# Transformer layer: sparse and biased attention, gated recurrence, mixture of experts

A Trainium2 kernel in raw Bass, and a series of changes to it. Each change is traced through the code, then its result is given.

SP streams weight chunks into a `ring` of seven slots, where ACT writes a rounded high part and DVE subtracts it in place to leave a low part, so that PE can multiply both parts. Chunks 0 to 11 are projections that land alternately in `psum` banks 0 to 1 and 2 to 3, and attention and recurrence steps run between them on banks 4 to 7. The up projections, the merge, the output projection and the router follow, and then a loop over expert items in which SP reloads gate, up and down weights into fixed homes. Ordering between engines is by hand-placed semaphores: `high_ready` and `low_ready` count parts, `half_used` passes ring halves from PE back to SP and `half_loaded` from SP to ACT, and `evacuated` frees the projection banks. In the expert loop `gu_used`, `down_used` and `y_mm` hold SP back until an item has finished with its weights.

## The inputs

The reference program's inputs, by name, type and shape:

~~~text
x: float32 [1, 256, 1024]
w_in: float32 [1, 1024, 5928]
w_up_a: float32 [1, 512, 1024]
w_up_b: float32 [1, 512, 1024]
w_out: float32 [1, 1024, 1024]
norm_mix: float32 [1, 1024]
norm_ffn: float32 [1, 1024]
norm_final: float32 [1024]
hgrn_norm: float32 [1, 4, 128]
lb_logits: float32 [2, 512]
rel_bias: float32 [32, 8]
w_router: float32 [1, 1024, 32]
b_router: float32 [1, 32]
w_gu: float32 [1, 32, 1024, 2048]
b_gu: float32 [1, 32, 2048]
w_down: float32 [1, 32, 1024, 1024]
b_down: float32 [1, 32, 1024]
~~~

## The kernel

This version passes the check below. Parts that the changes do not touch are left out, as marked.

~~~python
import math
from contextlib import ExitStack
import numpy as np
import concourse.bass as bass
from concourse import mybir
F32 = mybir.dt.float32
F32R = mybir.dt.float32r
I32 = mybir.dt.int32
U32 = mybir.dt.uint32
ALU = mybir.AluOpType
ACT = mybir.ActivationFunctionType
AX = mybir.AxisListType
P = 128
D, S = 1024, 256
NT = S // P
NJ = D // P
AH, AD = 8, 64
IH, ID = 8, 32
TOPK = min(256, S // 4)
BH, BD = 4, 128
NE, TOP_K, FF = 32, 4, 1024
BUCKETS, MAX_DIST = 32, 128
EPS = 1e-6
LIMIT, ALPHA = 7.0, 1.702
SLOTS = 64
MAX_ITEMS = NE + S * TOP_K // SLOTS
TAB = 64
NONCAUSAL = -3.0e38
TAKEN = -3.3e38
DROPPED = -1.0e30
PITCH = S + P - 1
SHIFTS = 32
IN_COLS = {"iq": 1536, "aq": 0, "ak": 512, "av": 1024, "bq": 1832, "bf": 2344, "bi": 2856,
           "bg": 3368, "ga0": 3880, "ga1": 4392, "gb0": 4904, "gb1": 5416}
ORDER = ["iq", "aq", "ak", "av", "bq", "bf", "bi", "bg", "ga0", "ga1", "gb0", "gb1"]
IDX_W = IH * ID + IH + ID
RING = 6
SLOTS_IN_RING = 7
CHUNK = 4096
HALF = CHUNK // 2
N_PRE = len(ORDER) + 4
RAW = 3
SPLIT = 6
UP_A, UP_B, OUT0, OUT1 = range(len(ORDER), N_PRE)
LEVELS = 7
def slot_of(chunk):
    if chunk == 0:
        return SLOTS_IN_RING - 1
    if chunk < SPLIT:
        return chunk % RAW
    if chunk < OUT0:
        return chunk % 2
    return RAW - 1 if chunk == OUT0 else RING - 1
def turn_of(chunk):
    return sum(slot_of(n) == slot_of(chunk) for n in range(SPLIT) if n <= chunk)
def half_turn(chunk):
    return (chunk - SPLIT) // 2 + 1
def parts_before(chunk):
    return chunk - 1 if chunk <= SPLIT else SPLIT - 1 + 2 * (chunk - SPLIT)
def high_slot(chunk):
    return RAW + slot_of(chunk)
GU_HOME = [[6, 9, 0, 8], [4, 7, 2, 5]]
DOWN_HOME = [[3, 1], [10, 1]]
AHEAD = 16
def t5_bucket(dist):
    exact = BUCKETS // 2
    if dist < exact:
        return max(dist, 0)
    return min(exact + int(math.log(dist / exact) / math.log(MAX_DIST / exact) * (BUCKETS - exact)),
               BUCKETS - 1)
def shape_constants():
    i = np.arange(P)
    cols = np.full((P, 1), -0.5, np.float32)
    consts = np.concatenate([
        np.eye(P), i[:, None] < i[None, :], np.ones((P, P)),
        np.where(i[None, :] <= i[:, None], 0.0, NONCAUSAL),
        np.broadcast_to(np.arange(S + SLOTS), (P, S + SLOTS)), cols,
        i[:, None] % NE == np.arange(NE)[None, :]], axis=1).astype(np.float32)
# ... lines 79 to 88 left out
def build(nc, x, w_in, w_up_a, w_up_b, w_out, norm_mix, norm_ffn, norm_final, hgrn_norm, lb_logits,
          rel_bias, w_router, b_router, w_gu, b_gu, w_down, b_down, consts, levels, onehot, out):
    ctx = ExitStack()
    with ctx:
        def sb(name, words, dt=F32, parts=P):
            return ctx.enter_context(nc.sbuf_tensor(name, [parts, words], dt))
        def sem(name):
            return ctx.enter_context(nc.semaphore(name))
        with ExitStack() as views:
            def rounded(name, words):
                return views.enter_context(nc.sbuf_tensor(name, [P, words], F32R))
# ... lines 100 to 103 left out
        ring = ctx.enter_context(nc.sbuf_tensor("ring", [P, SLOTS_IN_RING, CHUNK], F32))
# ... lines 105 to 125 left out
        psum = ctx.enter_context(nc.psum_tensor("psum", [P, 8, 512], F32))
        rel_rows = nc.dram_tensor("rel_rows", (AH, SHIFTS, PITCH + 1), F32)
        def banks(a, b):
            return psum[:, a:b, :].rearrange("p b n -> p (b n)")
# ... lines 130 to 177 left out
        def take(n):
            at[0] += n
            return tiny[:, at[0] - n:at[0]]
# ... lines 181 to 225 left out
        y_a_low_ready, y_b_high_ready, y_b_low_ready = (
            sem("y_a_low_ready"), sem("y_b_high_ready"), sem("y_b_low_ready"))
        evacuated = [sem("evacuated0"), sem("evacuated1")]
        rel_done, rel_row_ready = sem("rel_done"), sem("rel_row_ready")
        sig_ready = sem("sig_ready")
# ... lines 231 to 247 left out
        h2_ready, h2T_mm, router_mm, router_max, router_exp, sel_ready, pos_mm = (
            sem(n) for n in ("h2_ready", "h2T_mm", "router_mm", "router_max",
                             "router_exp", "sel_ready", "pos_mm"))
        table_ready, n_trips_ready = sem("table_ready"), sem("n_trips_ready")
        h2_ready_act, wr_ready, pick0_ready = sem("h2_ready_act"), sem("wr_ready"), sem("pick0_ready")
        xg_mm, xg_rows_ready, gates_ready, gatesT_mm, gatesT_ready = (
            sem(n) for n in ("xg_mm", "xg_rows_ready", "gates_ready", "gatesT_mm", "gatesT_ready"))
        pick_ready, comb_ready, gate_ready, act_ready = (
            sem(n) for n in ("pick_ready", "comb_ready", "gate_ready", "act_ready"))
        sigm_ready, xg_ready, actT_ready, combT_ready, y_ready = (
            sem(n) for n in ("sigm_ready", "xg_ready", "actT_ready", "combT_ready", "y_ready"))
        gather_mm, actT_mm, combT_mm, y_mm, all_mm = (
            sem(n) for n in ("gather_mm", "actT_mm", "combT_mm", "y_mm", "all_mm"))
        moe_dve, gate_mm = sem("moe_dve"), sem("gate_mm")
        final_ss, final_rs, out_ready, out_stored = (
            sem(n) for n in ("final_ss", "final_rs", "out_ready", "out_stored"))
        out_ready_act, gained = sem("out_ready_act"), sem("gained")
        w_in_v = w_in[0].rearrange("(p j) n -> p j n", j=NJ)
        up_v = [w[0].rearrange("(m p) n -> p m n", p=P) for w in (w_up_a, w_up_b)]
        out_v = w_out[0].rearrange("(m p) n -> p m n", p=P)
        gu_v = w_gu[0].rearrange("e (p j) n -> e p j n", j=NJ)
        down_v = w_down[0].rearrange("e (p m) n -> e p m n", m=NJ)
        def slot_in(n):
            w = IDX_W if n == 0 else 512
            return ring[:, slot_of(n), 0:NJ * w].rearrange("p (j n) -> p j n", j=NJ)
        def split_parts(n, form):
            return [slot_r[s][:, :].rearrange(form[0], **form[1]) for s in (high_slot(n), slot_of(n))]
        IN_FORM = ("p (j n) -> p j n", {"j": NJ})
        UP_FORM = ("p (m n) -> p m n", {"m": 4})
        def slot4(s):
            return homes[s].rearrange("p (m n) -> p m n", m=4)
        def slot_gu(p, c, b, half):
            return homes[GU_HOME[p][c]].rearrange("p (j b m h q) -> p j b h m q", j=2, b=2, h=2, q=4)[:, :, b, half]
        block = ctx.enter_context(nc.Block())
        @block.sync
        def _(sp):
            for r in range(NT):
                sp.dma_start(xr[:, r, :], x[0, r * P:(r + 1) * P, :]).then_inc(x_in[r], 16)
            for n in range(SPLIT):
# ... lines 287 to 307 left out
                if n == RAW + 2:
                    sp.wait_ge(w_used[GU_HOME[0][0]], 1)
                    src = gu_v[0:1, :, 0:2, :].rearrange("e p j n -> (e p) j n")
                    sp.dma_start(homes[GU_HOME[0][0]].rearrange("p (j n) -> p j n", j=2), src).then_inc(gu_loaded[0][0], 16)
                c0 = IN_COLS[ORDER[n]]
                w = IDX_W if n == 0 else 512
                sp.dma_start(slot_in(n), w_in_v[:, :, c0:c0 + w]).then_inc(w_loaded[s], 16)
            for n in range(SPLIT, OUT0):
                s = slot_of(n)
                for half in range(2):
                    if n < SPLIT + 2:
                        sp.wait_ge(w_used[s], turn_of(n))
                    else:
                        sp.wait_ge(half_used[s][half], half_turn(n) - 1)
                    if n < len(ORDER):
                        c0, j0 = IN_COLS[ORDER[n]], 4 * half
                        sp.dma_start(slot_in(n)[:, j0:j0 + 4, :], w_in_v[:, j0:j0 + 4, c0:c0 + 512]).then_inc(
                            half_loaded[s][half], 16)
# ... lines 326 to 334 left out
            def load_gu(e, p, c):
                src = gu_v[bass.ds(e, 1), :, 2 * c:2 * c + 2, :].rearrange("e p j n -> (e p) j n")
                sp.dma_start(homes[GU_HOME[p][c]].rearrange("p (j n) -> p j n", j=2), src).then_inc(gu_loaded[p][c], 16)
            def load_down(e, p, c):
                src = down_v[bass.ds(e, 1), :, 4 * c:4 * c + 4, :].rearrange("e p m n -> (e p) m n")
                sp.dma_start(slot4(DOWN_HOME[p][c]), src).then_inc(down1_loaded if c else down0_loaded[p], 16)
# ... lines 341 to 343 left out
            load_gu(0, 0, 2)
            sp.wait_ge(yb_ready, 1)
            load_gu(0, 0, 3)
            load_down(0, 0, 0)
            sp.wait_ge(merge_mm, NJ // 2)
            load_down(0, 0, 1)
            load_gu(1, 1, 0)
            load_down(1, 1, 0)
            sp.wait_ge(merge_ready, NJ // 2)
            load_gu(1, 1, 1)
            sp.wait_ge(w_used[slot_of(OUT0)], turn_of(SPLIT - 1) + 1)
            load_gu(1, 1, 2)
            sp.wait_ge(out_mm, 2 * NT)
            load_gu(1, 1, 3)
            def reload_gu(e, p, used):
                for c in range(4):
                    sp.wait_ge(gu_used[p][c], used)
                    load_gu(e, p, c)
            def reload_down0(e, p, used):
                sp.wait_ge(down_used, used)
                load_down(e, p, 0)
            def reload_down1(e, p, used):
                sp.wait_ge(y_mm, used + 1)
                load_down(e, p, 1)
            with sp.Fori(0, AHEAD // 2) as t:
                for p in range(2):
                    reload_gu(t * 2 + (p + 2), p, t + 1)
                    reload_down0(t * 2 + (p + 2), p, t * 2 + (p + 1))
                    reload_down1(t * 2 + (p + 1), p, t * 2 + (p + 1))
            reload_down1(AHEAD + 1, 1, AHEAD + 1)
            sp.wait_ge(table_ready, 1)
            n_trips = sp.value_load(table[0:1, 2 * TAB:2 * TAB + 1], min_val=NE // 2, max_val=MAX_ITEMS // 2)
            with sp.Fori(AHEAD // 2 + 1, n_trips) as t:
                for p in range(2):
                    e = sp.value_load(table[0:1, bass.ds(t * 2 + p, 1)], min_val=0, max_val=NE - 1)
                    reload_gu(e, p, t)
                    reload_down0(e, p, t * 2 + (p - 1))
                    reload_down1(e, p, t * 2 + p)
            for r in range(NT):
                sp.wait_ge(out_ready, r + 1)
                sp.dma_start(out[0, r * P:(r + 1) * P, 0:512], out_sb[:, r, 0:512]).then_inc(out_stored, 16)
            sp.wait_ge(out_stored, 32 * NT)
        @block.tensor
        def _(pe):
            mm = nc.tensor.matmul
            def transposes(src, bank0, done):
                for r in range(NT):
                    if r:
                        keep_warm(4, 7)
                    pe.wait_ge(*src(r))
                    dst = banks(bank0 + 2 * r, bank0 + 2 * r + 2).rearrange("p (j t) -> p j t", j=NJ)
# ... lines 395 to 397 left out
            def low_part(n, half=0):
                pe.wait_ge(low_ready, parts_before(n) + half + 1)
            def keep_warm(n, bank):
                for _ in range(n):
                    mm(psum[:, bank, 0:P], ident, ident, start=True, stop=True, skip_group_check=True)
# ... lines 403 to 443 left out
            def rows_tok(n, half):
# ... lines 445 to 457 left out
                return last
            def project(n, half):
                if half == 0 or n >= SPLIT:
                    pe.wait_ge(high_ready, parts_before(n) + half + 1)
                if half == 0 and n >= 2:
                    pe.wait_ge(evacuated[n % 2], n // 2)
                if n < SPLIT:
                    last = half_tok(n, half) if ORDER[n] == "av" else half_T(n, half)
                    if half:
                        last.then_inc(w_used[slot_of(n)], 1)
                else:
                    last = rows_tok(n, half) if ORDER[n] == "bi" else rows_T(n, half)
                    last.then_inc(half_used[slot_of(n)][half], 1)
            pe.wait_ge(cell_zero, 1)
# ... lines 472 to 499 left out
            def logits(r):
                keys = (r + 1) * P
                for m in range(4):
                    for a in range(2):
                        rows = slice(a * AD, (a + 1) * AD)
                        dst = banks(4, 8)[:, (4 * a + m) * keys:(4 * a + m + 1) * keys]
                        last = mm(dst, qT[rows, m, r * P:(r + 1) * P], kT[rows, m, 0:keys], start=True, stop=True)
                last.then_inc(logits_mm, 1)
            def probs_T(rnd):
                dst = banks(4, 6).rearrange("p (g q) -> p g q", q=P)
                for g in range(8):
                    src = probs[0][:, g, :] if rnd == 2 else \
                        probs[1][:, 4 * rnd + g // 2, (g % 2) * P:(g % 2 + 1) * P]
                    last = nc.tensor.transpose(dst[:, g, :], src, ident)
                last.then_inc(probsT_mm, 1)
# ... lines 515 to 523 left out
            def diagonal():
                dst = banks(6, 8).rearrange("p (g t) -> p g t", t=P)
                for g in range(BH * NT):
                    cols = slice(g * P, (g + 1) * P)
                    last = mm(dst[:, g, :], hk[:, cols], hq[:, cols], start=True, stop=True)
                last.then_inc(diag_mm, 1)
# ... lines 530 to 541 left out
            pe.wait_ge(hT_low_ready, NT)
            project(1, 0)
            pe.wait_ge(wT_ready, 1)
            for r in range(NT):
                last = nc.tensor.transpose(psum[:, 4, r * IH:(r + 1) * IH], wT[:, r * P:(r + 1) * P],
                                           ident[96:96 + IH, 96:96 + IH])
            last.then_inc(wT_mm, 1)
            project(1, 1)
            pe.wait_ge(evacuated[0], 1)
            scores(1)
            project(2, 0)
            project(2, 1)
            pe.wait_ge(relu_ready, 1)
            scores(0)
            for n in (3, 4, 5):
                project(n, 0)
                project(n, 1)
            pe.wait_ge(relu_ready, 2)
            pe.wait_ge(evacuated[1], 1)
            pe.wait_ge(evacuated[0], 2)
            logits(1)
            project(6, 0)
            pe.wait_ge(logits_ready, 1)
            logits(0)
            project(6, 1)
            pe.wait_ge(hgrn_ready, 1)
            diagonal()
            project(7, 0)
            level(0)
            project(7, 1)
            level(1)
            pe.wait_ge(probs_ready, 1)
            pe.wait_ge(logits_ready, 2)
            probs_T(0)
            project(8, 0)
            level(2)
            pe.wait_ge(probsT_ready, 1)
            probs_T(1)
            project(8, 1)
            level(3)
            pe.wait_ge(probs_ready, 2)
            pe.wait_ge(probsT_ready, 2)
            probs_T(2)
            project(9, 0)
            level(4)
            pe.wait_ge(probsT_ready, 3)
            pe.wait_ge(evacuated[1], 2)
            values()
            project(9, 1)
            level(5)
            project(10, 0)
            level(6)
            project(10, 1)
            level(7)
            project(11, 0)
            pe.wait_ge(mix_ready, 1)
            pe.wait_ge(evacuated[0], 4)
            for h in range(BH):
                cols = slice(h * P, (h + 1) * P)
# ... lines 601 to 603 left out
            last.then_inc(o_mm, 1)
            project(11, 1)
            def up(n, m, y_high, y_low):
                high, low = split_parts(n, UP_FORM)
                dst = psum[:, m // 2, (m % 2) * S:(m % 2 + 1) * S]
                cols = slice(m * P, (m + 1) * P)
                tok = [slice(k * S, (k + 1) * S) for k in range(4)]
                for k in range(4):
                    mm(dst, high[:, k, cols], y_high[:, tok[k]], start=(k == 0), stop=False)
                    mm(dst, high[:, k, cols], y_low[:, tok[k]], start=False, stop=False)
                for k in range(4):
                    last = mm(dst, low[:, k, cols], y_high[:, tok[k]], start=False, stop=(k == 3))
                return last
            pe.wait_ge(o_normed, 1)
            ob = hq.rearrange("p (r h e) -> p r h e", r=NT, h=BH)
            dst = banks(6, 8).rearrange("p (h t) -> p h t", h=BH)
            for h in range(BH):
                for r in range(NT):
                    last = nc.tensor.transpose(dst[:, h, r * P:(r + 1) * P], ob[:, r, h, :], ident)
            last.then_inc(yb_mm, 1)
            pe.wait_ge(ya_ready, 1)
            pe.wait_ge(y_a_low_ready, 1)
            pe.wait_ge(high_ready, parts_before(UP_A) + 2)
            low_part(UP_A, 1)
            pe.wait_ge(evacuated[0], len(ORDER) // 2)
            pe.wait_ge(evacuated[1], len(ORDER) // 2)
            for m in range(NJ):
                last = up(UP_A, m, y_a_high, y_a_low)
                if m % 2 and m < NJ - 1:
                    last.then_inc(up_a_mm, 1)
            last.then_inc(half_used[slot_of(UP_A)][1], 1)
            pe.wait_ge(y_b_high_ready, 1)
            pe.wait_ge(y_b_low_ready, 1)
            pe.wait_ge(high_ready, parts_before(UP_B) + 2)
            low_part(UP_B, 1)
            for m in range(NJ):
                if m % 2 == 0:
                    pe.wait_ge(up_a_ready, m // 2 + 1)
                last = up(UP_B, m, y_b_high, y_b_low)
                if m % 2:
                    last.then_inc(merge_mm, 1)
            pe.wait_ge(x_high_ready, 2)
# ... lines 646 to 654 left out
            def h2_transposes(r):
                dst = banks(2 * r, 2 * r + 2).rearrange("p (j t) -> p j t", j=NJ)
                for j in range(NJ):
                    if j == 0:
                        pe.wait_ge(h2_ready_act, r + 1)
                    if j % 4 == 0:
                        pe.wait_ge(h2_ready, 2 * r + j // 4 + 1)
                    last = nc.tensor.transpose(dst[:, j, :], h2[:, r, j, :], ident)
                    if j % 4 == 3:
                        last.then_inc(h2T_mm, 1)
            def router(r):
                pe.wait_ge(wr_ready, 1)
                for j in range(NJ):
                    if j % 4 == 0:
                        pe.wait_ge(h2T_ready_act if j else h2T_ready, r + 1)
                    last = mm(psum[:, 2 * r, 0:NE], h2T[:, j, r * P:(r + 1) * P],
                              wr_sb[:, j * NE:(j + 1) * NE], start=(j == 0), stop=(j == NJ - 1))
                last.then_inc(router_mm, 1)
            for r, half in halves:
                for m in range(NJ):
                    s = slot_of(len(ORDER) + 2 + m // 4)
                    if (r, half) == halves[0]:
                        if m % 4 == 0:
                            pe.wait_ge(w_loaded[s], 16 * (turn_of(SPLIT - 1) + 1 if m == 0 else 1))
                        if m % 2 == 0:
                            pe.wait_ge(merge_ready, m // 2 + 1)
                    last = mm(psum[:, 4 + 2 * r + half, :], mergedT[:, m, r * P:(r + 1) * P],
                              slot4(s)[:, m % 4, half * 512:(half + 1) * 512],
                              start=False, stop=(m == NJ - 1), skip_group_check=True)
                    if (r, half) == halves[-1] and m == 3:
                        last.then_inc(w_used[s], 1)
                last.then_inc(out_mm, 1)
                if (r, half) == halves[-2]:
                    h2_transposes(0)
            router(0)
            h2_transposes(1)
            keep_warm(2, 1)
            router(1)
            keep_warm(6, 3)
            pe.wait_ge(sel_ready, NT)
            mm(psum[:, 1, 0:3 * NE], before, sel_pad, start=True, stop=False, skip_group_check=True)
            mm(psum[:, 1, NE:3 * NE], ones, sel[:, 0, :].unsqueeze(1).broadcast_to([P, 2, NE]), start=False, stop=False,
               skip_group_check=True)
            mm(psum[:, 1, 2 * NE:3 * NE], ones, sel[:, 1, :], start=False, stop=True,
               skip_group_check=True).then_inc(pos_mm, 1)
            keep_warm(3, 3)
            def gather(r):
                for half in range(2):
                    last = mm(psum[half * 64:half * 64 + 64, 3, :], pick[:, r, :],
                              h2[:, r, 4 * half:4 * half + 4, :].rearrange("p j q -> p (j q)"),
                              start=(r == 0), stop=(r == NT - 1), skip_group_check=True)
                if r == NT - 1:
                    last.then_inc(xg_mm, 1)
            def gather_T():
                for c in range(4):
                    last = nc.tensor.transpose(psum[:, 3, c * P:(c + 1) * P], xg_sb[:, c * P:(c + 1) * P], ident)
                last.then_inc(gather_mm, 1)
            def combine(r, half):
                rows = slice(half * SLOTS, (half + 1) * SLOTS)
                return mm(psum[:, 4 + 2 * r + half, :], combT_sb[rows, r * P:(r + 1) * P], y_sb[rows, :],
                          start=False, stop=True, skip_group_check=True)
            pe.wait_ge(pick0_ready, 1)
            gather(0)
            pe.wait_ge(pick_ready, 1)
            gather(1)
            keep_warm(2, 0)
            pe.wait_ge(n_trips_ready, 1)
            n_trips = pe.value_load(table[0:1, 2 * TAB:2 * TAB + 1], min_val=NE // 2, max_val=MAX_ITEMS // 2)
            pe.wait_ge(xg_rows_ready, 1)
            gather_T()
            keep_warm(2, 0)
            pe.wait_ge(moe_bias_in, 128)
            def item(t, p):
                i = t * 2 + p
                pe.wait_ge(xg_ready, i + 1)
                for c in range(4):
                    pe.wait_ge(gu_loaded[p][c], t * 16 + 16)
                    for b in range(2):
# ... lines 733 to 751 left out
                for r, half in halves:
                    combine(r, half)
                pe.wait_ge(pick_ready, i + 2)
                gather(0)
                pe.wait_ge(act_ready, i + 1)
# ... lines 757 to 780 left out
                last.then_inc(y_mm, 1)
            with pe.Fori(0, n_trips) as t:
                item(t, 0)
                item(t, 1)
# ... lines 785 to 799 left out
        def _(act):
# ... lines 801 to 808 left out
            for r in range(NT):
                act.wait_ge(x_in[r], 16)
                f(junk, xr[:, r, :], ACT.Square, accum_out=ss[:, r:r + 1]).then_inc(squares, 1)
                act.wait_ge(squares, r + 1)
            def take_high(n, half=0):
                s = slot_of(n)
                if n < SPLIT:
                    act.wait_ge(w_loaded[s], 16 * turn_of(n))
                    f(slot_r[high_slot(n)][:, :], ring[:, s, :], ACT.Copy).then_inc(high_ready, 1)
                else:
                    act.wait_ge(half_loaded[s][half], 16 * half_turn(n))
                    words = slice(half * HALF, (half + 1) * HALF)
                    f(slot_r[high_slot(n)][:, words], ring[:, s, words], ACT.Copy).then_inc(high_ready, 1)
# ... lines 822 to 826 left out
            f(tiny_lb, tiny_lb, ACT.Exp).then_inc(lb_exp, 1)
            take_high(1)
            def chunk_done(n):
                if n < SPLIT:
                    act.wait_ge(w_used[slot_of(n)], turn_of(n))
                else:
                    act.wait_ge(half_used[slot_of(n)][1], half_turn(n))
            def proj(n):
                return banks(2 * (n % 2), 2 * (n % 2) + 2)
            take_high(2)
            take_high(3)
            chunk_done(1)
            f(qk_region[:, 0:1024], proj(1), ACT.Copy).then_inc(evacuated[1], 1)
            act.wait_ge(score_mm, 1)
            f(work[:, :], banks(4, 8), ACT.Relu, scale=ID ** -0.5).then_inc(relu_ready, 1)
            take_high(4)
            chunk_done(2)
            f(kT, proj(2).rearrange("p (m t) -> p m t", m=4), ACT.Copy).then_inc(evacuated[0], 1)
            act.wait_ge(score_mm, 2)
            f(work0[:, :].rearrange("p (g k) -> p g k", g=4), psum[:, 4:8, 0:2 * P], ACT.Relu,
              scale=ID ** -0.5).then_inc(relu_ready, 1)
            take_high(5)
            chunk_done(3)
            f(va_region[:, :], proj(3), ACT.Copy).then_inc(evacuated[1], 1)
            take_high(6, 0)
            take_high(6, 1)
            chunk_done(4)
            f(hq, proj(4), ACT.Sigmoid).then_inc(sig_ready, 1)
            take_high(7, 0)
            take_high(7, 1)
            chunk_done(5)
            f(hf, proj(5), ACT.Sigmoid).then_inc(evacuated[1], 1)
            for n, r in enumerate((1, 0)):
                act.wait_ge(max_ready, n + 1)
                for h in range(AH):
                    last = f(probs[r][:, h, :], probs[r][:, h, :], ACT.Exp, bias=row_max[r][:, h:h + 1],
                             accum_out=den[r][:, h:h + 1])
                last.then_inc(exp_ready, 1)
            chunk_done(6)
            f(vb_region, proj(6), ACT.Copy).then_inc(evacuated[0], 1)
            take_high(8, 0)
            take_high(8, 1)
            def copy_probsT(rnd):
                act.wait_ge(probsT_mm, rnd + 1)
                src = banks(4, 6).rearrange("p (h s q) -> p h s q", h=4, s=2)
                f(pT0[:, 4 * rnd:4 * rnd + 4, P:S], src[:, :, 0, :], ACT.Copy)
                f(pT1[:, 4 * rnd:4 * rnd + 4, :], src[:, :, 1, :], ACT.Copy).then_inc(probsT_ready, 1)
            chunk_done(7)
            f(silu_g, proj(7), ACT.Sigmoid).then_inc(sig_ready, 1)
            copy_probsT(0)
            take_high(9, 0)
            take_high(9, 1)
            copy_probsT(1)
            for r in range(NT):
                act.dma_start(work[:, r * D:(r + 1) * D], x[0, r * P:(r + 1) * P, :]).then_inc(x_back, 16)
            chunk_done(8)
            f(sig_a[:, 0:1024], proj(8), ACT.Sigmoid).then_inc(evacuated[0], 1)
            act.wait_ge(probsT_mm, 3)
            f(pT0[:, :, 0:P], banks(4, 6).rearrange("p (h q) -> p h q", h=AH), ACT.Copy).then_inc(probsT_ready, 1)
            take_high(10, 0)
            take_high(10, 1)
            act.wait_ge(ya_mm, 1)
            f(y_a_high, banks(4, 6), ACT.Copy).then_inc(ya_ready, 1)
            act.dma_start(g_ffn, norm_ffn[0].rearrange("(p j) -> p j", j=NJ)).then_inc(ffn_gain_in, 16)
            chunk_done(9)
            f(sig_a[:, 1024:2048], proj(9), ACT.Sigmoid).then_inc(evacuated[1], 1)
            take_high(11, 0)
            take_high(11, 1)
            chunk_done(10)
            f(sig_b[:, 0:1024], proj(10), ACT.Sigmoid).then_inc(evacuated[0], 1)
            take_high(12, 0)
            take_high(12, 1)
            act.wait_ge(o_mm, 1)
            f(hk, banks(6, 8), ACT.Square).then_inc(o_squared, 1)
            act.dma_start(wr_sb, w_router[0].rearrange("(p j) e -> p (j e)", j=NJ)).then_inc(router_w_in, 16)
            take_high(13, 0)
            chunk_done(11)
            f(sig_b[:, 1024:2048], proj(11), ACT.Sigmoid).then_inc(evacuated[1], 1)
            take_high(13, 1)
            act.wait_ge(yb_ready, 1)
            f(y_b_high, hf, ACT.Copy).then_inc(y_b_high_ready, 1)
            f(ident_r, ident, ACT.Copy).then_inc(x_high_ready, 1)
            act.wait_ge(x_back, 32)
            f(x_high, work[:, :], ACT.Copy).then_inc(x_high_ready, 1)
            act.wait_ge(y_mm, 1)
            for g in range(4):
                rows = slice(g * NE, (g + 1) * NE)
                act.dma_start(bias_gu[rows, :], b_gu[0][:, (g // 2) * FF:(g // 2 + 1) * FF]).then_inc(moe_bias_in, 16)
                act.dma_start(bias_dn[rows, :], b_down[0][:, (g % 2) * 512:(g % 2 + 1) * 512]).then_inc(moe_bias_in, 16)
            def copy_h2T(r):
                act.wait_ge(h2T_mm, 2 * r + 2)
                f(h2T[:, 4:8, r * P:(r + 1) * P], psum[:, 2 * r + 1, :].rearrange("p (j t) -> p j t", j=4),
                  ACT.Copy).then_inc(h2T_ready_act, 1)
            for n in range(2 * NT):
                if n == 2 * NT - 1:
                    copy_h2T(0)
# ... lines 923 to 945 left out
            def item(i):
# ... lines 947 to 955 left out
                f(y_sb, psum[:, 2, :], ACT.Copy).then_inc(y_ready, 1)
            with act.Fori(0, n_trips) as t:
                item(t * 2)
                item(t * 2 + 1)
# ... lines 960 to 970 left out
        def _(dve):
            v = nc.vector
            steps = [0]
            def link(ins):
                steps[0] += 1
                ins.then_inc(dve_step, 1)
                dve.wait_ge(dve_step, steps[0])
            def bc(ap, shape):
                return ap.broadcast_to(shape)
# ... lines 980 to 994 left out
            for r in range(NT):
                dve.wait_ge(hT_high_ready, r + 1)
                cols = slice(r * P, (r + 1) * P)
                v.tensor_tensor(hT_low[:, :, cols], hT[:, :, cols], hT_high[:, :, cols].bitcast(F32),
                                ALU.subtract).then_inc(hT_low_ready, 1)
            def take_low(n, half=0):
                dve.wait_ge(high_ready, parts_before(n) + half + 1)
                words = slice(0, CHUNK) if n < SPLIT else slice(half * HALF, (half + 1) * HALF)
                v.tensor_tensor(slot_r[slot_of(n)][:, words], ring[:, slot_of(n), words],
                                slot_r[high_slot(n)][:, words].bitcast(F32), ALU.subtract).then_inc(low_ready, 1)
            take_low(1)
            dve.wait_ge(lb_exp, 1)
            link(v.tensor_tensor(lbm, lb0, lb1, ALU.add))
# ... lines 1008 to 1010 left out
            def proj(n):
                return banks(2 * (n % 2), 2 * (n % 2) + 2)
# ... lines 1013 to 1017 left out
            def top_keys(n, r, sc, relu, between=None):
                dve.wait_ge(relu_ready, n)
                link(v.tensor_scalar(sc, relu[:, 0, :], w_idx[:, r, 0:1], None, ALU.mult))
                for at in range(1, IH):
                    h = 4 * (at % 2) + at // 2
                    link(v.scalar_tensor_tensor(sc, relu[:, at, :], w_idx[:, r, h:h + 1], sc, ALU.mult, ALU.add))
                own = sc[:, r * P:(r + 1) * P]
                link(v.tensor_tensor(own, own, noncausal, ALU.add))
                for k in range(TOPK // 8):
                    if k == 5 and between:
                        take_low(between)
                    link(v.max(top8, sc))
                    link(v.match_replace(sc, top8, sc, TAKEN))
                link(v.tensor_scalar(sc, sc, TAKEN, DROPPED, ALU.not_equal, ALU.mult))
                v.tensor_tensor(own, own, noncausal, ALU.add).then_inc(masks_ready, 1)
            take_low(2)
            dve.wait_ge(wT_mm, 1)
            v.tensor_scalar(w_idx, psum[:, 4, 0:NT * IH].rearrange("p (r h) -> p r h", r=NT), IH ** -0.5, None,
                            ALU.mult).then_inc(evacuated[0], 1)
            dve.wait_ge(evacuated[0], 1)
            take_low(3)
            top_keys(1, 1, score1, relu1, between=4)
            take_low(5)
            top_keys(2, 0, score0, relu0)
            dve.wait_ge(sig_ready, 1)
            v.scalar_tensor_tensor(hq, proj(4), BD ** -0.5, hq, ALU.mult, ALU.mult).then_inc(evacuated[0], 1)
            take_low(6, 0)
            take_low(6, 1)
            def biased_logits(n, r, bias):
                dve.wait_ge(logits_mm, n + 1)
                dve.wait_ge(bias_ready, n + 1)
                keys = (r + 1) * P
                v.scalar_tensor_tensor(probs[r], banks(4, 8)[:, 0:AH * keys].rearrange("p (h s) -> p h s", h=AH),
                                       AD ** -0.5, bias, ALU.mult, ALU.add).then_inc(logits_ready, 1)
            def row_maxima(n, r):
                dve.wait_ge(logits_ready, n + 1)
                link(v.tensor_reduce(row_max[r], probs[r], AX.X, ALU.max))
                v.tensor_scalar(row_max[r], row_max[r], -1.0, None, ALU.mult).then_inc(max_ready, 1)
            biased_logits(0, 1, bias1)
            take_low(7, 0)
            take_low(7, 1)
            dve.wait_ge(evacuated[1], 3)
            for h in range(BH):
                fh = hf[:, h * S:(h + 1) * S]
# ... lines 1062 to 1071 left out
            v.tensor_tensor(hq, hq, hf, ALU.mult).then_inc(level_ready, 1)
            take_low(8, 0)
            dve.wait_ge(level_ready, 1)
            offset = [0]
# ... lines 1076 to 1099 left out
            def normalise(n, r):
                keys = (r + 1) * P
                dve.wait_ge(exp_ready, n)
                link(v.reciprocal(den[r], den[r]))
                v.tensor_tensor(probs[r], probs[r], bc(den[r].unsqueeze(2), [P, AH, keys]),
                                ALU.mult).then_inc(probs_ready, 1)
            products = next_level(0, products)
            normalise(1, 1)
            take_low(8, 1)
            products = next_level(1, products)
            dve.wait_ge(sig_ready, 2)
            v.tensor_tensor(silu_g, proj(7), silu_g, ALU.mult).then_inc(evacuated[1], 1)
            take_low(9, 0)
            normalise(2, 0)
            products = next_level(2, products)
            take_low(9, 1)
            products = next_level(3, products)
            take_low(10, 0)
            products = next_level(4, products)
            take_low(10, 1)
            products = next_level(5, products)
            dve.wait_ge(ya_ready, 1)
            v.tensor_tensor(y_a_low, banks(4, 6), y_a_high.bitcast(F32), ALU.subtract).then_inc(y_a_low_ready, 1)
            take_low(11, 0)
            products = next_level(6, products)
            take_low(11, 1)
            next_level(7, products)
            take_low(12, 0)
            take_low(12, 1)
            dve.wait_ge(o_squared, 1)
            v.tensor_reduce(o_ss, hk.rearrange("p (g e) -> p g e", e=BD), AX.X, ALU.add).then_inc(o_squares, 1)
            dve.wait_ge(o_rs_ready, 1)
            o3 = hq.rearrange("p (g e) -> p g e", e=BD)
            v.tensor_tensor(o3, banks(6, 8).rearrange("p (g e) -> p g e", e=BD),
                            bc(o_rs.unsqueeze(2), [P, NT * BH, BD]), ALU.mult).then_inc(o_normed, 1)
            take_low(13, 0)
            take_low(13, 1)
            dve.wait_ge(yb_mm, 1)
            for h in range(BH):
                cols = slice(h * S, (h + 1) * S)
                last = v.scalar_tensor_tensor(hf[:, cols], banks(6, 8)[:, cols], g_hgrn[:, h:h + 1], silu_g[:, cols],
                                              ALU.mult, ALU.mult)
            last.then_inc(yb_ready, 1)
            dve.wait_ge(y_b_high_ready, 1)
            v.tensor_tensor(y_b_low, hf, y_b_high.bitcast(F32), ALU.subtract).then_inc(y_b_low_ready, 1)
            for n in range(2):
                dve.wait_ge(evacuated[n], len(ORDER) // 2)
            for b in range(NJ // 2):
                cols = slice(b * 512, (b + 1) * 512)
                if b < NJ // 2 - 1:
                    dve.wait_ge(up_a_mm, b + 1)
                else:
                    dve.wait_ge(half_used[slot_of(UP_A)][1], half_turn(UP_A))
                v.tensor_tensor(sig_a[:, cols], psum[:, b, :], sig_a[:, cols], ALU.mult).then_inc(up_a_ready, 1)
            dve.wait_ge(up_a_ready, NJ // 2)
            for b in range(NJ // 2):
                cols = slice(b * 512, (b + 1) * 512)
                dve.wait_ge(merge_mm, b + 1)
                if b:
                    dve.wait_ge(merge_ready, b)
                link(v.tensor_tensor(merge_b, psum[:, b, :], sig_b[:, cols], ALU.mult))
                v.tensor_tensor(hT_region[:, cols], merge_b, sig_a[:, cols], ALU.add).then_inc(merge_ready, 1)
            dve.wait_ge(ffn_gain_in, 16)
            dve.wait_ge(router_w_in, 16)
            wr3 = wr_sb.rearrange("p (j e) -> p j e", j=NJ)
            v.tensor_tensor(wr3, wr3, bc(g_ffn.unsqueeze(2), [P, NJ, NE]), ALU.mult).then_inc(wr_ready, 1)
            def route(r):
                dve.wait_ge(router_mm, r + 1)
                dve.wait_ge(rs_ready, NT + r + 1)
# ... lines 1169 to 1180 left out
            def rows_out(r):
                dve.wait_ge(out_mm, 2 * r + 2)
                stream = psum[:, 5 + 2 * r, :].rearrange("p (q j) -> p j q", j=NJ)
                for tiles in (slice(0, 4), slice(4, 8)):
                    v.tensor_copy(h2[:, r, tiles, 64:128], stream[:, tiles]).then_inc(h2_ready, 1)
            def copy_h2T(r):
                dve.wait_ge(h2T_mm, 2 * r + 1)
                v.tensor_copy(h2T[:, 0:4, r * P:(r + 1) * P],
                              psum[:, 2 * r, :].rearrange("p (j t) -> p j t", j=4)).then_inc(h2T_ready, 1)
# ... lines 1190 to 1199 left out
            def first_pick(r):
                return v.tensor_scalar(pick[:, r, :], iota[:, 0:SLOTS], pos[:, r, 0:1], rs[:, r:r + 1], ALU.is_equal,
                                       ALU.mult)
            first_pick(0).then_inc(pick0_ready, 1)
            first_pick(1).then_inc(pick_ready, 1)
            counts = psum[:, 1, 2 * NE:3 * NE]
            link(v.tensor_scalar(n_over, counts, float(SLOTS), None, ALU.is_gt))
# ... lines 1207 to 1214 left out
            def rows_to_columns(n):
                dve.wait_ge(gather_mm, n)
                v.tensor_tensor(xgT_sb.rearrange("p (c h s) -> p c h s", c=4, h=2),
                                psum[:, 3, :].rearrange("p (c h s) -> p c h s", c=4, h=2),
                                bc(g_rows.unsqueeze(3), [P, 4, 2, SLOTS]), ALU.mult).then_inc(xg_ready, 1)
# ... lines 1220 to 1245 left out
            def item(t, p):
# ... lines 1247 to 1250 left out
                for r in range(NT):
                    last = v.tensor_scalar(pick[:, r, :], iota[:, bass.ds(s0_next, SLOTS)],
                                           pos[:, r, bass.ds(e_next, 1)], rs[:, r:r + 1], ALU.is_equal, ALU.mult)
                last.then_inc(pick_ready, 1)
                e = dve.value_load(table[0:1, bass.ds(i, 1)], min_val=0, max_val=NE - 1)
                s0 = dve.value_load(table[0:1, bass.ds(i + TAB, 1)], min_val=0, max_val=S)
# ... lines 1257 to 1272 left out
                rows_to_columns(i + 2)
            with dve.Fori(0, n_trips) as t:
                item(t, 0)
                item(t, 1)
# ... lines 1277 to 1293 left out
            def root(dst, src, width, n, done):
                g.tensor_scalar(src, src, 1.0 / width, EPS, ALU.mult, ALU.add).then_inc(pool_step, 1)
                steps[0] += 1
                pool.wait_ge(pool_step, steps[0])
                g.tensor_tensor(dst, src, minus_half.broadcast_to([P, n]), ALU.pow).then_inc(done, 1)
# ... lines 1299 to 1315 left out
            def mean_root(r, done):
                g.tensor_scalar(ms[:, 2 * r:2 * r + 1], ms[:, 2 * r:2 * r + 1], ms[:, 2 * r + 1:2 * r + 2], EPS,
                                ALU.add, ALU.add).then_inc(pool_step, 1)
                steps[0] += 1
                pool.wait_ge(pool_step, steps[0])
                g.tensor_tensor(rs[:, r:r + 1], ms[:, 2 * r:2 * r + 1], minus_half, ALU.pow).then_inc(done, 1)
# ... lines 1322 to 1327 left out
INPUTS = ["x", "w_in", "w_up_a", "w_up_b", "w_out", "norm_mix", "norm_ffn", "norm_final", "hgrn_norm",
          "lb_logits", "rel_bias", "w_router", "b_router", "w_gu", "b_gu", "w_down", "b_down"]
def kernel(**inputs):
    import concourse.bacc as bacc
    from concourse.bass_utils import run_bass_kernel_spmd as run
    nc = bacc.Bacc("TRN2", target_bir_lowering=False, num_devices=1, dynamic_dma_scratch_size=1024)
    arrays = {f"in_{n}": np.ascontiguousarray(inputs[n]) for n in INPUTS}
# ... lines 1335 to 1341 left out
    args = [nc.dram_tensor(n, a.shape, mybir.dt.from_np(a.dtype), kind="ExternalInput").ap()
            for n, a in arrays.items()]
    out = nc.dram_tensor("out_y", inputs["x"].shape, F32, kind="ExternalOutput").ap()
# ... lines 1345 to 1347 left out
~~~

## The check

Each version is built for the chip and then run in the instruction-level simulator with its race detector on. The run must end, and the outputs must be finite and agree with the reference within bounds. A version can fail by a data race (a PSUM bank conflict among them), a semaphore race, a deadlock, NaN or inf, wrong values, a read of memory that it has not written, or a refusal by the build. The simulator fills memory that was never written with NaN and refuses most reads of bytes that still belong to an earlier tile.

## Change 1, to the kernel above

This one passes the check and is taken as given; some later changes start from it.

~~~diff
--- before.py
+++ after.py
@@ -355,8 +355,8 @@
             load_gu(1, 1, 2)
             sp.wait_ge(out_mm, 2 * NT)
             load_gu(1, 1, 3)
-            def reload_gu(e, p, used):
-                for c in range(4):
+            def reload_gu(e, p, used, chunks=range(4)):
+                for c in chunks:
                     sp.wait_ge(gu_used[p][c], used)
                     load_gu(e, p, c)
             def reload_down0(e, p, used):
~~~

## Change 2, to the kernel above

~~~diff
--- before.py
+++ after.py
@@ -687,8 +687,9 @@
                 if (r, half) == halves[-2]:
                     h2_transposes(0)
             router(0)
+            keep_warm(5, 1)
             h2_transposes(1)
-            keep_warm(2, 1)
+            keep_warm(3, 1)
             router(1)
             keep_warm(6, 3)
             pe.wait_ge(sel_ready, NT)
@@ -713,9 +714,8 @@
                 rows = slice(half * SLOTS, (half + 1) * SLOTS)
                 return mm(psum[:, 4 + 2 * r + half, :], combT_sb[rows, r * P:(r + 1) * P], y_sb[rows, :],
                           start=False, stop=True, skip_group_check=True)
-            pe.wait_ge(pick0_ready, 1)
+            pe.wait_ge(pick_ready, 1)
             gather(0)
-            pe.wait_ge(pick_ready, 1)
             gather(1)
             keep_warm(2, 0)
             pe.wait_ge(n_trips_ready, 1)
~~~

The change adds `keep_warm(5, 1)` after `router(0)`, lengthens the next bank 1 run to three, and puts `gather(0)` behind `pick_ready` instead of `pick0_ready`. Two things are to be checked: whether every read of the first transposes in `psum` bank 1 has ended before `keep_warm(5, 1)` writes there, and whether `pick_ready` at 1 covers both `first_pick` writes to `pick`.

`h2_transposes(0)` fills `banks(0, 2)`, and ACT's `copy_h2T(0)` reads bank 1 and increments `h2T_ready_act`. `router(0)` waits for that semaphore at 1 when j is 4, and `keep_warm(5, 1)` stands behind this wait on PE, so the read has ended. A warm matmul has `start=True` and writes columns 0 to 127 of bank 1. `h2_transposes(1)` uses banks 2 and 3, and the two routers write banks 0 and 2, so no sum is open in bank 1. The `before` matmul that later opens a sum there has `start=True`.

DVE issues `first_pick(0).then_inc(pick0_ready, 1)` and next `first_pick(1).then_inc(pick_ready, 1)`. The PSUM page of the Trainium skill says that VectorE's queue is strict FIFO and that an increment attached to an engine instruction fires on its completion, so `pick_ready` at 1 covers both rows of `pick`. The two adjacent writes have no wait between them, so the later wait closes no circle. Item i still asks for `i + 2`, after one increment here and one per item.

Verdict: it passes the check.

Result: the version passed the check.

## Change 3, on top of change 1

~~~diff
--- before.py
+++ after.py
@@ -61,7 +61,7 @@
     return RAW + slot_of(chunk)
 GU_HOME = [[6, 9, 0, 8], [4, 7, 2, 5]]
 DOWN_HOME = [[3, 1], [10, 1]]
-AHEAD = 16
+FREE, AHEAD = 10, 16
 def t5_bucket(dist):
     exact = BUCKETS // 2
     if dist < exact:
@@ -365,11 +365,17 @@
             def reload_down1(e, p, used):
                 sp.wait_ge(y_mm, used + 1)
                 load_down(e, p, 1)
-            with sp.Fori(0, AHEAD // 2) as t:
+            with sp.Fori(0, FREE // 2) as t:
                 for p in range(2):
                     reload_gu(t * 2 + (p + 2), p, t + 1)
                     reload_down0(t * 2 + (p + 2), p, t * 2 + (p + 1))
                     reload_down1(t * 2 + (p + 1), p, t * 2 + (p + 1))
+            with sp.Fori(FREE // 2, AHEAD // 2) as t:
+                for p in range(2):
+                    reload_gu(t * 2 + (p + 2), p, t + 1, range(0, 2))
+                    reload_down1(t * 2 + (p + 1), p, t * 2 + (p + 1))
+                    reload_gu(t * 2 + (p + 2), p, t + 1, range(2, 4))
+                    reload_down0(t * 2 + (p + 2), p, t * 2 + (p + 1))
             reload_down1(AHEAD + 1, 1, AHEAD + 1)
             sp.wait_ge(table_ready, 1)
             n_trips = sp.value_load(table[0:1, 2 * TAB:2 * TAB + 1], min_val=NE // 2, max_val=MAX_ITEMS // 2)
@@ -561,9 +567,9 @@
             pe.wait_ge(evacuated[0], 2)
             logits(1)
             project(6, 0)
+            project(6, 1)
             pe.wait_ge(logits_ready, 1)
             logits(0)
-            project(6, 1)
             pe.wait_ge(hgrn_ready, 1)
             diagonal()
             project(7, 0)
@@ -626,8 +632,9 @@
             pe.wait_ge(high_ready, parts_before(UP_A) + 2)
             low_part(UP_A, 1)
             pe.wait_ge(evacuated[0], len(ORDER) // 2)
-            pe.wait_ge(evacuated[1], len(ORDER) // 2)
             for m in range(NJ):
+                if m == NJ // 2:
+                    pe.wait_ge(evacuated[1], len(ORDER) // 2)
                 last = up(UP_A, m, y_a_high, y_a_low)
                 if m % 2 and m < NJ - 1:
                     last.then_inc(up_a_mm, 1)
@@ -856,6 +863,7 @@
             take_high(7, 1)
             chunk_done(5)
             f(hf, proj(5), ACT.Sigmoid).then_inc(evacuated[1], 1)
+            take_high(8, 0)
             for n, r in enumerate((1, 0)):
                 act.wait_ge(max_ready, n + 1)
                 for h in range(AH):
@@ -864,7 +872,6 @@
                 last.then_inc(exp_ready, 1)
             chunk_done(6)
             f(vb_region, proj(6), ACT.Copy).then_inc(evacuated[0], 1)
-            take_high(8, 0)
             take_high(8, 1)
             def copy_probsT(rnd):
                 act.wait_ge(probsT_mm, rnd + 1)
@@ -1034,6 +1041,7 @@
             dve.wait_ge(wT_mm, 1)
             v.tensor_scalar(w_idx, psum[:, 4, 0:NT * IH].rearrange("p (r h) -> p r h", r=NT), IH ** -0.5, None,
                             ALU.mult).then_inc(evacuated[0], 1)
+            take_low(2)
             dve.wait_ge(evacuated[0], 1)
             take_low(3)
             top_keys(1, 1, score1, relu1, between=4)
@@ -1133,7 +1141,6 @@
             v.tensor_tensor(o3, banks(6, 8).rearrange("p (g e) -> p g e", e=BD),
                             bc(o_rs.unsqueeze(2), [P, NT * BH, BD]), ALU.mult).then_inc(o_normed, 1)
             take_low(13, 0)
-            take_low(13, 1)
             dve.wait_ge(yb_mm, 1)
             for h in range(BH):
                 cols = slice(h * S, (h + 1) * S)
@@ -1151,6 +1158,8 @@
                 else:
                     dve.wait_ge(half_used[slot_of(UP_A)][1], half_turn(UP_A))
                 v.tensor_tensor(sig_a[:, cols], psum[:, b, :], sig_a[:, cols], ALU.mult).then_inc(up_a_ready, 1)
+                if b == 0:
+                    take_low(13, 1)
             dve.wait_ge(up_a_ready, NJ // 2)
             for b in range(NJ // 2):
                 cols = slice(b * 512, (b + 1) * 512)
~~~

The change splits the SP reload loop at `FREE`, moves `project(6, 1)`, `take_high(8, 0)`, `take_low(13, 1)` and the `evacuated[1]` wait, and adds `take_low(2)` after the `w_idx` write. Two things are to be checked: whether the `y_mm` wait between the `reload_gu` calls can always be met, and whether each part is subtracted once and `low_ready` agrees with `parts_before`.

In the second loop t runs from 5 to 7. With i = 2t + p, a step waits for `gu_used[p][c]` at t + 1, `y_mm` at i + 2 and `down_used` at i + 1. ACT wants `y_mm` at 1 before the biases that PE awaits ahead of item 0, so item i brings it to i + 2. Item i's `gu` and first down chunk left SP in step i - 2, its second down chunk in step i - 1, so the middle wait is met.

`take_low(2)` now stands twice on DVE: just before `dve.wait_ge(wT_mm, 1)` and behind the `w_idx` write. `slot_r[2]` is the F32R view of `ring[:, 2, :]`, so the first call overwrites what the second reads. Between them DVE waits on PE's `wT_mm` and ACT's `high_ready`; the first call signals `low_ready` for chunk 2, but it awaits the same `high_ready` value itself and PE issues the `wT_mm` transposes before `project(2, 0)`, so neither wait follows it. The read of `ring` is unordered, a data race.

A chip could get wrong values too: slot 2 ends as raw minus twice high. `low_ready` also runs one ahead of `parts_before`, but the second call comes before `take_low(3)`, so the race is met first.

Verdict: it fails with a data race.

Result: the version failed with a data race.

~~~text
RaceCondition: Single-core race (core 0)
READ(ring) without proper synchronization with prior op WRITE(slot_r2) which is DVE instruction #20, but this READ is only synchronized with DVE instructions through #17.
Prior Instruction I-2535 : DVE TensorTensor wait:S[high_ready]>=2 out=[dt.float32r@slot_r2_set:[[4096, 128], [1, 4096]]] in=[dt.float32@ring_set+8192:[[28672, 128], [1, 4096]], dt.float32@slot_r5_set:[[4096, 128], [1, 4096]]] op=AluOpType.subtract  update:S[low_ready]++1
Current Instruction I-2539 : DVE TensorTensor wait:S[high_ready]>=2 out=[dt.float32r@slot_r2_set:[[4096, 128], [1, 4096]]] in=[dt.float32@ring_set+8192:[[28672, 128], [1, 4096]], dt.float32@slot_r5_set:[[4096, 128], [1, 4096]]] op=AluOpType.subtract  update:S[low_ready]++1
~~~

## Change 4, on top of change 1

This one passes the check and is taken as given; a later change starts from it.

~~~diff
--- before.py
+++ after.py
@@ -61,7 +61,7 @@
     return RAW + slot_of(chunk)
 GU_HOME = [[6, 9, 0, 8], [4, 7, 2, 5]]
 DOWN_HOME = [[3, 1], [10, 1]]
-AHEAD = 16
+FREE, AHEAD = 10, 16
 def t5_bucket(dist):
     exact = BUCKETS // 2
     if dist < exact:
@@ -259,6 +259,8 @@
         gather_mm, actT_mm, combT_mm, y_mm, all_mm = (
             sem(n) for n in ("gather_mm", "actT_mm", "combT_mm", "y_mm", "all_mm"))
         moe_dve, gate_mm = sem("moe_dve"), sem("gate_mm")
+        last_gu_loaded = [sem("last_gu_loaded0"), sem("last_gu_loaded1")]
+        last_down_loaded = [sem("last_down_loaded0"), sem("last_down_loaded1")]
         final_ss, final_rs, out_ready, out_stored = (
             sem(n) for n in ("final_ss", "final_rs", "out_ready", "out_stored"))
         out_ready_act, gained = sem("out_ready_act"), sem("gained")
~~~

## Change 5, on top of change 4

~~~diff
--- before.py
+++ after.py
@@ -259,8 +259,6 @@
         gather_mm, actT_mm, combT_mm, y_mm, all_mm = (
             sem(n) for n in ("gather_mm", "actT_mm", "combT_mm", "y_mm", "all_mm"))
         moe_dve, gate_mm = sem("moe_dve"), sem("gate_mm")
-        last_gu_loaded = [sem("last_gu_loaded0"), sem("last_gu_loaded1")]
-        last_down_loaded = [sem("last_down_loaded0"), sem("last_down_loaded1")]
         final_ss, final_rs, out_ready, out_stored = (
             sem(n) for n in ("final_ss", "final_rs", "out_ready", "out_stored"))
         out_ready_act, gained = sem("out_ready_act"), sem("gained")
@@ -367,11 +365,17 @@
             def reload_down1(e, p, used):
                 sp.wait_ge(y_mm, used + 1)
                 load_down(e, p, 1)
-            with sp.Fori(0, AHEAD // 2) as t:
+            with sp.Fori(0, FREE // 2) as t:
                 for p in range(2):
                     reload_gu(t * 2 + (p + 2), p, t + 1)
                     reload_down0(t * 2 + (p + 2), p, t * 2 + (p + 1))
                     reload_down1(t * 2 + (p + 1), p, t * 2 + (p + 1))
+            with sp.Fori(FREE // 2, AHEAD // 2) as t:
+                for p in range(2):
+                    reload_gu(t * 2 + (p + 2), p, t + 1, range(0, 2))
+                    reload_down1(t * 2 + (p + 1), p, t * 2 + (p + 1))
+                    reload_gu(t * 2 + (p + 2), p, t + 1, range(2, 4))
+                    reload_down0(t * 2 + (p + 2), p, t * 2 + (p + 1))
             reload_down1(AHEAD + 1, 1, AHEAD + 1)
             sp.wait_ge(table_ready, 1)
             n_trips = sp.value_load(table[0:1, 2 * TAB:2 * TAB + 1], min_val=NE // 2, max_val=MAX_ITEMS // 2)
@@ -563,9 +567,9 @@
             pe.wait_ge(evacuated[0], 2)
             logits(1)
             project(6, 0)
+            project(6, 1)
             pe.wait_ge(logits_ready, 1)
             logits(0)
-            project(6, 1)
             pe.wait_ge(hgrn_ready, 1)
             diagonal()
             project(7, 0)
@@ -628,8 +632,9 @@
             pe.wait_ge(high_ready, parts_before(UP_A) + 2)
             low_part(UP_A, 1)
             pe.wait_ge(evacuated[0], len(ORDER) // 2)
-            pe.wait_ge(evacuated[1], len(ORDER) // 2)
             for m in range(NJ):
+                if m == NJ // 2:
+                    pe.wait_ge(evacuated[1], len(ORDER) // 2)
                 last = up(UP_A, m, y_a_high, y_a_low)
                 if m % 2 and m < NJ - 1:
                     last.then_inc(up_a_mm, 1)
@@ -858,6 +863,7 @@
             take_high(7, 1)
             chunk_done(5)
             f(hf, proj(5), ACT.Sigmoid).then_inc(evacuated[1], 1)
+            take_high(8, 0)
             for n, r in enumerate((1, 0)):
                 act.wait_ge(max_ready, n + 1)
                 for h in range(AH):
@@ -866,7 +872,6 @@
                 last.then_inc(exp_ready, 1)
             chunk_done(6)
             f(vb_region, proj(6), ACT.Copy).then_inc(evacuated[0], 1)
-            take_high(8, 0)
             take_high(8, 1)
             def copy_probsT(rnd):
                 act.wait_ge(probsT_mm, rnd + 1)
@@ -904,9 +909,9 @@
             take_high(13, 0)
             chunk_done(11)
             f(sig_b[:, 1024:2048], proj(11), ACT.Sigmoid).then_inc(evacuated[1], 1)
-            take_high(13, 1)
             act.wait_ge(yb_ready, 1)
             f(y_b_high, hf, ACT.Copy).then_inc(y_b_high_ready, 1)
+            take_high(13, 1)
             f(ident_r, ident, ACT.Copy).then_inc(x_high_ready, 1)
             act.wait_ge(x_back, 32)
             f(x_high, work[:, :], ACT.Copy).then_inc(x_high_ready, 1)
@@ -1032,10 +1037,10 @@
                     link(v.match_replace(sc, top8, sc, TAKEN))
                 link(v.tensor_scalar(sc, sc, TAKEN, DROPPED, ALU.not_equal, ALU.mult))
                 v.tensor_tensor(own, own, noncausal, ALU.add).then_inc(masks_ready, 1)
-            take_low(2)
             dve.wait_ge(wT_mm, 1)
             v.tensor_scalar(w_idx, psum[:, 4, 0:NT * IH].rearrange("p (r h) -> p r h", r=NT), IH ** -0.5, None,
                             ALU.mult).then_inc(evacuated[0], 1)
+            take_low(2)
             dve.wait_ge(evacuated[0], 1)
             take_low(3)
             top_keys(1, 1, score1, relu1, between=4)
@@ -1135,7 +1140,6 @@
             v.tensor_tensor(o3, banks(6, 8).rearrange("p (g e) -> p g e", e=BD),
                             bc(o_rs.unsqueeze(2), [P, NT * BH, BD]), ALU.mult).then_inc(o_normed, 1)
             take_low(13, 0)
-            take_low(13, 1)
             dve.wait_ge(yb_mm, 1)
             for h in range(BH):
                 cols = slice(h * S, (h + 1) * S)
@@ -1153,6 +1157,8 @@
                 else:
                     dve.wait_ge(half_used[slot_of(UP_A)][1], half_turn(UP_A))
                 v.tensor_tensor(sig_a[:, cols], psum[:, b, :], sig_a[:, cols], ALU.mult).then_inc(up_a_ready, 1)
+                if b == 0:
+                    take_low(13, 1)
             dve.wait_ge(up_a_ready, NJ // 2)
             for b in range(NJ // 2):
                 cols = slice(b * 512, (b + 1) * 512)
~~~

The change drops four semaphores, splits the SP reload loop at `FREE`, and moves several projection, `take_high` and `take_low` steps and the `evacuated[1]` wait. Two things are to be checked: whether ACT can finish `take_high(8, 0)` before the exponentials without a cycle of waits through PE, SP and DVE, and whether the second loop's `y_mm` wait can be met before `gu` chunks 2 and 3 are reloaded.

`take_high(8, 0)` waits for `half_loaded[0][0]` at 32. SP issues that load once `half_used[0][0]` is 1, which `project(6, 0)` increments with its last matmul. That projection needs `high_ready` at 6 and `evacuated[0]` at 3; the three increments are `w_idx`, `kT` and `hq`, and `hq` needs `sig_ready` at 1. ACT's shares all stand before the new place, and DVE's `hq`, `take_low(6, 0)` and, for the moved `project(6, 1)`, `take_low(6, 1)` stand before `biased_logits(0, 1, bias1)`. The chain reaches neither `max_ready` nor an exponential, so no cycle forms.

In the second loop t is 5 to 7 and the step is i = 2t + p. ACT wants `y_mm` at 1 before the biases that PE awaits ahead of item 0, so item i brings it to the i + 2 that SP asks for. Item i's `gu` and first down chunk were issued in step i - 2, its second down chunk in step i - 1, so it ends without this step's loads.

One `take_low(2)` remains, before `take_low(3)` and behind `wT_mm`, which PE signals before `project(2, 0)`. The `evacuated[1]` wait stands at m = 4, and `up` writes `psum[:, m // 2, ...]`, so the first write to bank 2 still comes behind it. `take_low(13, 1)` follows `yb_ready` and `up_a_mm` at 1, both ahead of `low_part(UP_B, 1)`.

Verdict: it passes the check.

Result: the version passed the check.

## Change 6, on top of change 1

~~~diff
--- before.py
+++ after.py
@@ -61,7 +61,7 @@
     return RAW + slot_of(chunk)
 GU_HOME = [[6, 9, 0, 8], [4, 7, 2, 5]]
 DOWN_HOME = [[3, 1], [10, 1]]
-AHEAD = 16
+FREE, AHEAD = 10, 16
 def t5_bucket(dist):
     exact = BUCKETS // 2
     if dist < exact:
@@ -561,9 +561,9 @@
             pe.wait_ge(evacuated[0], 2)
             logits(1)
             project(6, 0)
+            project(6, 1)
             pe.wait_ge(logits_ready, 1)
             logits(0)
-            project(6, 1)
             pe.wait_ge(hgrn_ready, 1)
             diagonal()
             project(7, 0)
@@ -626,8 +626,9 @@
             pe.wait_ge(high_ready, parts_before(UP_A) + 2)
             low_part(UP_A, 1)
             pe.wait_ge(evacuated[0], len(ORDER) // 2)
-            pe.wait_ge(evacuated[1], len(ORDER) // 2)
             for m in range(NJ):
+                if m == NJ // 2:
+                    pe.wait_ge(evacuated[1], len(ORDER) // 2)
                 last = up(UP_A, m, y_a_high, y_a_low)
                 if m % 2 and m < NJ - 1:
                     last.then_inc(up_a_mm, 1)
@@ -856,6 +857,7 @@
             take_high(7, 1)
             chunk_done(5)
             f(hf, proj(5), ACT.Sigmoid).then_inc(evacuated[1], 1)
+            take_high(8, 0)
             for n, r in enumerate((1, 0)):
                 act.wait_ge(max_ready, n + 1)
                 for h in range(AH):
@@ -864,7 +866,6 @@
                 last.then_inc(exp_ready, 1)
             chunk_done(6)
             f(vb_region, proj(6), ACT.Copy).then_inc(evacuated[0], 1)
-            take_high(8, 0)
             take_high(8, 1)
             def copy_probsT(rnd):
                 act.wait_ge(probsT_mm, rnd + 1)
@@ -902,9 +903,9 @@
             take_high(13, 0)
             chunk_done(11)
             f(sig_b[:, 1024:2048], proj(11), ACT.Sigmoid).then_inc(evacuated[1], 1)
-            take_high(13, 1)
             act.wait_ge(yb_ready, 1)
             f(y_b_high, hf, ACT.Copy).then_inc(y_b_high_ready, 1)
+            take_high(13, 1)
             f(ident_r, ident, ACT.Copy).then_inc(x_high_ready, 1)
             act.wait_ge(x_back, 32)
             f(x_high, work[:, :], ACT.Copy).then_inc(x_high_ready, 1)
@@ -1030,10 +1031,10 @@
                     link(v.match_replace(sc, top8, sc, TAKEN))
                 link(v.tensor_scalar(sc, sc, TAKEN, DROPPED, ALU.not_equal, ALU.mult))
                 v.tensor_tensor(own, own, noncausal, ALU.add).then_inc(masks_ready, 1)
-            take_low(2)
             dve.wait_ge(wT_mm, 1)
             v.tensor_scalar(w_idx, psum[:, 4, 0:NT * IH].rearrange("p (r h) -> p r h", r=NT), IH ** -0.5, None,
                             ALU.mult).then_inc(evacuated[0], 1)
+            take_low(2)
             dve.wait_ge(evacuated[0], 1)
             take_low(3)
             top_keys(1, 1, score1, relu1, between=4)
@@ -1133,7 +1134,6 @@
             v.tensor_tensor(o3, banks(6, 8).rearrange("p (g e) -> p g e", e=BD),
                             bc(o_rs.unsqueeze(2), [P, NT * BH, BD]), ALU.mult).then_inc(o_normed, 1)
             take_low(13, 0)
-            take_low(13, 1)
             dve.wait_ge(yb_mm, 1)
             for h in range(BH):
                 cols = slice(h * S, (h + 1) * S)
@@ -1151,6 +1151,8 @@
                 else:
                     dve.wait_ge(half_used[slot_of(UP_A)][1], half_turn(UP_A))
                 v.tensor_tensor(sig_a[:, cols], psum[:, b, :], sig_a[:, cols], ALU.mult).then_inc(up_a_ready, 1)
+                if b == 0:
+                    take_low(13, 1)
             dve.wait_ge(up_a_ready, NJ // 2)
             for b in range(NJ // 2):
                 cols = slice(b * 512, (b + 1) * 512)
~~~

The change defines `FREE`, moves `project(6, 1)` ahead of `logits(0)`, shifts several `take_high` and `take_low` calls, and delays the `evacuated[1]` wait to the middle of the `UP_A` loop. Two things are to be checked: whether `up` writes only `psum` banks covered by `evacuated[0]` before that wait, and whether the moved `take_high` and `take_low` calls keep `high_ready` and `low_ready` in part order without a deadlock.

`up` writes `psum[:, m // 2, ...]`, so m from 0 to 3 stays in banks 0 and 1. `proj(n)` gives even chunks banks 0 and 1, odd chunks banks 2 and 3. The six increments of `evacuated[0]` are `w_idx`, `kT`, `hq`, `vb_region` and the first halves of `sig_a` and `sig_b`, so at 6 banks 0 and 1 have been read out. The wait on `evacuated[1]` stands at m = 4, ahead of the first write to bank 2. Its last increment is ACT's read of `proj(11)`, behind `project(11, 1)`, which PE issues before `UP_A`.

ACT still takes (8, 0) tenth, (8, 1) eleventh and (13, 1) twenty-first. `take_high(8, 0)` needs SP's load behind `project(6, 0)`, which needs DVE's `hq` and `take_low(6, 0)`, both ahead of `biased_logits(0, 1, bias1)`, as is the `take_low(6, 1)` that the moved `project(6, 1)` needs. DVE keeps one `take_low(2)`, before `take_low(3)` and behind `wT_mm`, which PE signals before `project(2, 0)`. `take_high(13, 1)` follows `yb_ready`, which DVE sets before `take_low(13, 1)`. That call follows `up_a_mm` at 1, and PE asks for `low_ready` at 21 only after the `UP_A` loop, so no wait closes a circle.

Verdict: it passes the check.

Result: the version passed the check.
